# A change to a kernel

A Trainium2 kernel in raw Bass. Each change is traced through the code before it is run; then its result is given, and at the end why.

## The inputs

From the reference program:

~~~python
D_MODEL = 1024
BATCH = 1
SEQ = 256
DEPTH = 4
N_MIXERS = 3
N_MLA = (DEPTH + 2) // 3
N_MOBA = (DEPTH + 1) // 3
N_SSD = DEPTH // 3
NORM_EPS = 1e-6
NEG_INF = -1e30
MAX_POS_OFFSET = 4096
MLA_HEADS = 16
MLA_Q_RANK = 256
MLA_KV_RANK = 256
MLA_NOPE = 128
MLA_ROPE = 64
MLA_V = 128
ROPE_BASE = 10000.0
ATTN_QBLOCK = 128
MOBA_HEADS = 8
MOBA_HEAD_DIM = D_MODEL // MOBA_HEADS
MOBA_BLOCK = 256
MOBA_TOPK = 3
MOBA_QCHUNK = 16
REL_BUCKETS = 32
REL_MAX_DIST = 128
SSD_INNER = 2 * D_MODEL
SSD_HEAD_DIM = 64
SSD_HEADS = SSD_INNER // SSD_HEAD_DIM
SSD_GROUPS = 2
SSD_HEADS_PER_GROUP = SSD_HEADS // SSD_GROUPS
SSD_STATE = 128
SSD_CONV = 4
SSD_CONV_DIM = SSD_INNER + 2 * SSD_GROUPS * SSD_STATE
SSD_IN_DIM = SSD_INNER + SSD_CONV_DIM + SSD_HEADS
SSD_CHUNK = 128
MLP_HIDDEN = 4 * D_MODEL
kernel_name = 'hybrid_mla_moba_ssd_trunk'
~~~

The reference program's inputs, by name, type and shape:

~~~text
x: float32 [1, 256, 1024]
positions: int32 [1, 256]
norm_mix: float32 [4, 1024]
norm_mlp: float32 [4, 1024]
norm_final: float32 [1024]
rel_bias: float32 [32, 8]
mla_w_in: float32 [2, 1024, 576]
mla_q_norm: float32 [2, 256]
mla_w_uq: float32 [2, 256, 3072]
mla_kv_norm: float32 [2, 256]
mla_w_ukv: float32 [2, 256, 4096]
mla_w_o: float32 [2, 2048, 1024]
moba_w_qkv: float32 [1, 1024, 3072]
moba_w_o: float32 [1, 1024, 1024]
ssd_w_in: float32 [1, 1024, 4640]
ssd_conv_w: float32 [1, 4, 2560]
ssd_conv_b: float32 [1, 2560]
ssd_dt_bias: float32 [1, 32]
ssd_a_log: float32 [1, 32]
ssd_d: float32 [1, 32]
ssd_norm: float32 [1, 2048]
ssd_w_out: float32 [1, 2048, 1024]
mlp_w1: float32 [4, 1024, 4096]
mlp_w2: float32 [4, 4096, 1024]
~~~

## The kernel

This version passes the check below. Parts that the changes do not touch are left out, as marked.

~~~python
import math
from contextlib import ExitStack
import numpy as np
import concourse.bass as bass
from concourse import mybir
F32 = mybir.dt.float32
F32R = mybir.dt.float32r
I32 = mybir.dt.int32
ALU = mybir.AluOpType
ACT = mybir.ActivationFunctionType
AX = mybir.AxisListType
P = 128
SEQ = 256
T = SEQ // P
DM = 1024
KD = DM // P
# ... lines 17 to 24 left out
AHEAD = 3
MLA_H, NOPE, ROPE, VD, QR, KVR = 16, 128, 64, 128, 256, 256
MLA_GRP = 4
MLA_SCALE = (NOPE + ROPE) ** -0.5
MOBA_H, MOBA_D = 8, 128
MOBA_SCALE = MOBA_D ** -0.5
BUCKETS, MAX_DIST = 32, 128
SSD_IN, SSD_HD, SSD_H, SSD_G, SSD_N, SSD_CONV = 2048, 64, 32, 2, 128, 4
# ... lines 33 to 51 left out
        half = BUCKETS // 2
# ... lines 53 to 58 left out
class Jobs:
    def __init__(self, bank_ready, bank_free):
        self.bank_ready, self.bank_free = bank_ready, bank_free
        self.at = {}
# ... lines 63 to 65 left out
    def add(self, key, bank=None, ready=None, freed=None):
        b = (self.last + 1) % 4 if bank is None else bank
        self.last = b
        if ready is None:
            self.n_ready[b] += 1
            ready = (self.bank_ready[b], self.n_ready[b])
        if freed is None:
            self.n_free[b] += 1
            freed = (self.bank_free[b], self.n_free[b])
        assert key not in self.at, key
        self.at[key] = (b, ready, freed, self.prev_freed[b])
        self.prev_freed[b] = freed
def build(nc, A, out, stages):
    ctx = ExitStack()
    with ctx:
        def sb(name, shape, dt=F32, c=ctx):
            return c.enter_context(nc.sbuf_tensor(name, shape, dt))
        def sem(name):
            return ctx.enter_context(nc.semaphore(name))
# ... lines 85 to 90 left out
        xn = sb("xn", [P, T, DM])
# ... lines 92 to 94 left out
        ident = sb("ident", [P, P])
        mask = sb("mask", [P, 384])
        junk = sb("junk", [P, DM])
# ... lines 98 to 100 left out
        neghalf = sb("neghalf", [P, 4])
        acc = [[ctx.enter_context(nc.psum_tensor(f"acc{t}{h}", [P, 512], F32)) for h in range(2)] for t in range(T)]
        bank = [ctx.enter_context(nc.psum_tensor(f"bank{b}", [P, 512], F32)) for b in range(4)]
        raw_loaded = [sem(f"raw_loaded{s}") for s in range(SLOTS)]
        w_hi_done = [sem(f"w_hi_done{s}") for s in range(SLOTS)]
        w_split = [sem(f"w_split{s}") for s in range(SLOTS)]
        w_used = [sem(f"w_used{s}") for s in range(SLOTS)]
        bank_ready = [sem(f"bank_ready{b}") for b in range(4)]
        bank_free = [sem(f"bank_free{b}") for b in range(4)]
        ident_loaded = sem("ident_loaded")
        mask_loaded = sem("mask_loaded")
        x_loaded = [sem(f"x_loaded{t}") for t in range(T)]
        x_ready = sem("x_ready")
        gain_loaded = sem("gain_loaded")
        ssq_done = sem("ssq_done")
        ms_done = sem("ms_done")
        rstd_done = sem("rstd_done")
        xn_done = sem("xn_done")
        pool_const = sem("pool_const")
        h_hi_done = sem("h_hi_done")
        acc_done = sem("acc_done")
        relu_done = sem("relu_done")
        usq_done = sem("usq_done")
        uhi_done = sem("uhi_done")
        ulo_done = sem("ulo_done")
        out_stored = sem("out_stored")
        dve_seq = sem("dve_seq")
# ... lines 128 to 137 left out
        drow = sb("drow", [ZT, 2])
        drows = sb("drows", [ZT, 2, SSD_HD])
        scol = sb("scol", [P, P + ZT])
# ... lines 141 to 147 stand in the diff
        with ExitStack() as stage:
            relu = sb("relu", [P, 2, 512], F32, stage)
            rsq = sb("rsq", [P, 2, 512], F32, stage)
            uhi = sb("uhi", [P, 2, 2, SEQ], F32R, stage)
# ... lines 152 to 154 left out
        with ExitStack() as stage:
# ... lines 156 to 174 left out
                ang = sb("ang", [P, 4, T, ROPE // 2], F32, mla)
            bias = sb("bias", [P, MOBA_H, 384], F32, stage)
# ... lines 177 to 208 stand in the diff
        mla_sems = {L: {n: sem(f"{n}_{L}") for n in
                        ("c_ssq_done", "c_ms_done", "c_rstd_done", "cn_done", "c_hi_done", "kp_done", "q_roped")}
                    for kind, L, i in stages if kind == "mla"}
        rope_loaded = sem("rope_loaded")
        qkvg_loaded = sem("qkvg_loaded")
        ang_done = sem("ang_done")
        sin_done = sem("sin_done")
        bias_dram = nc.dram_tensor("bias_rows", (MOBA_H, P, 384), F32, kind="Internal").ap()
        rel_loaded = sem("rel_loaded")
        brow_stored = sem("brow_stored")
        bias_loaded = sem("bias_loaded")
        units, first = [], {}
        def unit(key, a, b, *srcs):
            first[key] = len(units)
            units.append((a, b, srcs))
        def rows(w, lo, hi):
            return w[lo:hi, :].rearrange("(k p) n -> p k n", p=P)
        def cols(w, lo, hi):
            return w[:, lo:hi].rearrange("(k p) n -> p k n", p=P)
        def used(key):
            return w_used[first[key] % SLOTS], first[key] // SLOTS + 1
        jobs = Jobs(bank_ready, bank_free)
# ... lines 231 to 243 left out
        def plan_attn(L, heads, piece, w_o):
            for h in range(heads + 1):
# ... lines 246 to 251 left out
                    jobs.add(("O", L, h - 1))
                last = heads // 2 - 1
# ... lines 254 to 260 stand in the diff
                     cols(A["mla_w_uq"][i], MLA_GRP * (NOPE + ROPE) * g, MLA_GRP * (NOPE + ROPE) * (g + 1)))
                jobs.add(("qpe", L, g))
# ... lines 263 to 302 left out
        def plan_ssd(L):
            w = A["ssd_w_in"][0]
# ... lines 305 to 341 stand in the diff
        stage_unit = {}
        for j, (kind, L, i) in enumerate(stages):
# ... lines 344 to 354 left out
        for j, (kind, L, i) in enumerate(stages):
# ... lines 356 to 368 left out
        def open_job(te, key):
            b, _, _, before = jobs.at[key]
            if before:
                te.wait_ge(*before)
            return bank[b]
        def job_ready(eng, key):
            eng.wait_ge(*jobs.at[key][1])
            return bank[jobs.at[key][0]]
        def ready(key):
            return jobs.at[key][1][0]
        def freed(key):
            return jobs.at[key][2][0]
        def job_copied(eng, key):
            eng.wait_ge(*jobs.at[key][2])
        split_to = {"act": 0, "dve": 0}
        def act_splits(act, key, ahead=AHEAD):
            while split_to["act"] < min(first.get(key, key) + ahead + 1, len(units)):
                n = split_to["act"]
                s, k = n % SLOTS, n // SLOTS
                e = units[n][0] * units[n][1]
                act.wait_ge(raw_loaded[s], raw_count[n])
                if k:
                    act.wait_ge(w_used[s], k)
                nc.scalar.activation(whi[:, s, :e], raw[:, s, :e], ACT.Copy).then_inc(w_hi_done[s], 1)
                split_to["act"] += 1
        def dve_splits(dve, key, ahead=AHEAD):
            while split_to["dve"] < min(first.get(key, key) + ahead + 1, len(units)):
                n = split_to["dve"]
                s, k = n % SLOTS, n // SLOTS
                e = units[n][0] * units[n][1]
                dve.wait_ge(w_hi_done[s], k + 1)
                nc.vector.tensor_tensor(wlo[:, s, :e], raw[:, s, :e], whi[:, s, :e].bitcast(F32),
                                        ALU.subtract).then_inc(w_split[s], 1)
                split_to["dve"] += 1
        dve_count = [0]
        def link(dve, ins):
            dve_count[0] += 1
            ins.then_inc(dve_seq, 1)
            dve.wait_ge(dve_seq, dve_count[0])
# ... lines 408 to 413 left out
        def tok(t):
            return slice(t * P, (t + 1) * P)
# ... lines 416 to 510 left out
        def pe_tr(te, j, t, halves=(0, 1)):
# ... lines 512 to 518 left out
        def tile_ready(te, j, t, halves=(0, 1)):
# ... lines 520 to 529 left out
        def pe_channels(te, ps, key, width, parts=None):
# ... lines 531 to 576 left out
        def pe_out(te, key, lhs, first_unit, last_unit, tiles=range(T)):
# ... lines 578 to 584 left out
        def pe_out_last(te, keys, lhs, lhs_ready, j, begun=False):
# ... lines 586 to 628 left out
        acc_rounds, rounds = {}, 0
        for j, (kind, L, i) in enumerate(stages):
# ... lines 631 to 679 left out
        for kind, L, i in stages:
# ... lines 681 to 963 left out
        def dve_mla(dve, j, L, i):
# ... lines 965 to 981 left out
            for t in range(T):
                src = ps[:, t * ROPE:(t + 1) * ROPE].unsqueeze(1)
# ... lines 984 to 1021 left out
        def act_moba_piece(act, L, h):
# ... lines 1023 to 1032 left out
            nc.scalar.activation(kT[:, h % 2, 0, :], ps[:, SEQ:2 * SEQ], ACT.Copy).then_inc(freed(key), 1)
# ... lines 1034 to 1052 left out
        def pe_bias(te):
# ... lines 1054 to 1056 left out
            nc.tensor.matmul(ps[0:MOBA_H, 0:384], relx[:], onehot[:], start=True, stop=True).then_inc(ready("bias"), 1)
        def dve_bias(dve):
            ps = job_ready(dve, "bias")
            nc.vector.tensor_copy(biasrow[:], ps[0:MOBA_H, 0:384]).then_inc(freed("bias"), 1)
        def pool_bias_store(pool):
            job_copied(pool, "bias")
            pool.dma_start(bias_dram, biasrow[:].unsqueeze(1).to_broadcast([MOBA_H, P, 384])).then_inc(brow_stored, 16)
        def pool_bias_load(pool, j):
            pool.wait_ge(brow_stored, 16)
            wait_x(pool, j, T - 1)
            for dst, off, n in ((bias[:, :, P:3 * P], P - 1, 2 * P), (bias[:, :, 0:P], 2 * P - 1, P)):
# ... lines 1068 to 1073 stand in the diff
                pe_channels(te, open_job(te, key), key, units[first[key]][1])
            pe_first_channels(te, j, ["dt", ("cv", 0)])
            te.wait_ge(ssd_loaded, 96)
            te.wait_ge(drows_done, 1)
            ps = open_job(te, "scol")
# ... lines 1079 to 1093 stand in the diff
                    te.wait_ge(silu_done, 2)
                    ps = open_job(te, "cb")
                    for g in range(SSD_G):
                        for c in range(T):
                            i = g * T + c
# ... lines 1099 to 1157 stand in the diff
                    te.wait_ge(glo_done, n + 1)
# ... lines 1159 to 1165 stand in the diff
            v = dtv[0:SSD_H]
            act_splits(act, "dt")
            act.wait_ge(ssd_loaded, 96)
            nc.scalar.activation(headc[:, 2:3], headc[:, 1:2], ACT.Exp).then_inc(da_done, 1)
            act.wait_ge(dt_abs, 1)
            nc.scalar.activation(v[:, EXP, :], v[:, U, :], ACT.Exp, scale=-1.0).then_inc(dt_exp, 1)
            act.wait_ge(dt_u, 1)
            nc.scalar.activation(v[:, LN, :], v[:, U, :], ACT.Ln).then_inc(dt_ln, 1)
            ps = job_ready(act, "scol")
            nc.scalar.activation(scol[:, 0:116], ps[:, 0:116], ACT.Copy)
# ... lines 1176 to 1184 stand in the diff
                s = n % 2
                if n >= 2:
                    act.wait_ge(silu_done, n - 1)
                nc.scalar.activation(cvin[:, s, :, SSD_CONV - 1:], ps[:].rearrange("p (i n) -> p i n", i=2), ACT.Copy)
                for i in range(2):
                    tile = 16 + 2 * n + i if n < 2 else 2 * (n - 2) + i
                    ins = nc.scalar.activation(cacc[:, s, i, :], ps[:, i * SEQ:(i + 1) * SEQ], ACT.Identity,
                                               bias=scol[:, 80 + tile:81 + tile], scale=scol[:, 60 + tile:61 + tile])
# ... lines 1193 to 1220 stand in the diff
                for i in range(2):
# ... lines 1222 to 1256 stand in the diff
            nc.vector.tensor_copy(drows[:], drow[:].unsqueeze(2).to_broadcast([ZT, 2, SSD_HD])).then_inc(drows_done, 1)
            nc.vector.memset(cvin[:, :, :, 0:SSD_CONV - 1], 0.0)
            dve_splits(dve, "dt")
            ps = job_ready(dve, "dt")
            nc.vector.tensor_scalar(v[:, DT, :], ps[0:SSD_H, 0:SEQ], headc[:, 0:1], None, ALU.add).then_inc(freed("dt"), 1)
# ... lines 1262 to 1272 left out
            link(dve, nc.vector.tensor_tensor(v[:, LN, :], v[:, LN, :], v[:, DEC, :], ALU.add))
            link(dve, nc.vector.tensor_tensor(v[:, LN, :], v[:, LN, :], v[:, DD, :], ALU.mult))
            link(dve, nc.vector.tensor_tensor(v[:, LN, :], v[:, LN, :], v[:, EXP, :], ALU.mult))
            nc.vector.scalar_tensor_tensor(out=v[:, DTO, :], in0=v[:, DT, :], scalar=0.0, in1=v[:, LN, :], op0=ALU.max,
# ... lines 1277 to 1287 stand in the diff
                s = n % 2
                for tap in range(SSD_CONV - 2, -1, -1):
                    for i in range(2):
                        tile = 16 + 2 * n + i if n < 2 else 2 * (n - 2) + i
                        ins = nc.vector.scalar_tensor_tensor(out=cacc[:, s, i, :], in0=cvin[:, s, i, tap:tap + SEQ],
                                                             scalar=scol[:, 20 * tap + tile:20 * tap + tile + 1],
                                                             in1=cacc[:, s, i, :], op0=ALU.mult, op1=ALU.add)
                    if tap:
                        link(dve, ins)
                ins.then_inc(conv_done, 1)
            def diffs(q):
# ... lines 1299 to 1328 stand in the diff
                    tile = 2 * n + i
# ... lines 1330 to 1337 stand in the diff
                dve.wait_ge(ghi_done, n + 1)
                for i in range(2):
                    ins = nc.vector.scalar_tensor_tensor(out=glo[:, n % 2, i, :], in0=gy[:, n % 2, i, :],
                                                         scalar=scol[:, 100 + 2 * n + i:101 + 2 * n + i],
                                                         in1=ghi[:, n % 2, i, :].bitcast(F32), op0=ALU.mult,
                                                         op1=ALU.subtract)
                ins.then_inc(glo_done, 1)
            def mean_square(g):
# ... lines 1346 to 1447 stand in the diff
            for t in range(T):
                ins = nc.vector.tensor_scalar(ang[:, 0, t, :], invf[:], pos_f[:, t:t + 1], None, ALU.mult)
            link(dve, ins)
# ... lines 1451 to 1461 left out
        def act_angles(act):
            act.wait_ge(ang_done, 1)
            nc.scalar.activation(csn[:, :, 1, 0, :], ang[:, 2], ACT.Sin, scale=-1.0).then_inc(sin_done, 1)
# ... lines 1465 to 1469 left out
        def _(sp):
            def gains(j):
# ... lines 1472 to 1475 left out
                if j == NN - 1:
                    src = A["norm_final"].unsqueeze(0)
                else:
                    kind, L, _ = stages[j]
                    src = A["norm_mlp" if kind == "mlp" else "norm_mix"][L:L + 1, :]
                sp.dma_start(gbc[:], src.to_broadcast([P, DM])).then_inc(gain_loaded, 16)
            sp.dma_start(x[:, 0, :], A["x"][0, tok(0), :]).then_inc(x_loaded[0], 16)
# ... lines 1483 to 1485 left out
            for n, (a, b, srcs) in enumerate(units):
# ... lines 1487 to 1494 left out
                for i, src in enumerate(srcs):
                    dst = raw[:, s, :a * b].rearrange("p (a b) -> p a b", a=a)[:, :, i * w:(i + 1) * w]
# ... lines 1497 to 1610 left out
~~~

## The check

Each version is built for the chip and then run in the instruction-level simulator with its race detector on. The run must end, and the outputs must be finite and agree with the reference within bounds. A version can fail by a data race, a semaphore race, a deadlock, NaN or inf, wrong values, a read of memory that it has not written, or a refusal by the build. The simulator fills memory that was never written with NaN and refuses most reads of bytes that still belong to an earlier tile.

## Change 1, to the kernel above

~~~diff
--- before.py
+++ after.py
@@ -141,7 +141,7 @@
         upper = sb("upper", [P, P])
         ones = sb("ones", [P, 1])
         headc = sb("headc", [SSD_H, 4])
-        tokv = sb("tokv", [P, 6, SSD_H])
+        tokv = sb("tokv", [P, 5, SSD_H])
         g_ms = sb("g_ms", [P, SSD_G, T])
         g_rstd = sb("g_rstd", [P, SSD_G, T])
         kp = sb("kp", [P, T, 4, ROPE])
@@ -177,32 +177,32 @@
         dtv = xn[:].rearrange("p t (a n) -> p (t a) n", n=SEQ)
         xdt = xn[:, 0, :].rearrange("p (c n) -> p c n", c=T)
         dxdt = xn[:, 1, 0:512]
-        prevT = xn[:, 1, 512:1024]
-        y_sb = junk[:].rearrange("p (c n) -> p c n", c=T)
+        cross = junk[:].rearrange("p (h n) -> p h n", h=8)
         with ExitStack() as stage:
             xsT = sb("xsT", [P, ZT, SEQ], F32, stage)
             BT = sb("BT", [P, SSD_G, SEQ], F32, stage)
             CT = sb("CT", [P, SSD_G, SEQ], F32, stage)
-            Btok = sb("Btok", [P, SSD_G, P], F32, stage)
+            cbx = sb("cbx", [P, SSD_G, P], F32, stage)
             cbm = sb("cbm", [P, SSD_G, T, P], F32, stage)
             dec = sb("dec", [P, 4, 8, P], F32, stage)
             with ExitStack() as conv_stage:
                 cvin = sb("cvin", [P, 2, 2, SEQ + SSD_CONV - 1], F32, conv_stage)
                 cacc = sb("cacc", [P, 2, 2, SEQ], F32, conv_stage)
+            ghi = sb("ghi", [P, 2, 2, SEQ], F32R, stage)
+            glo = sb("glo", [P, 2, 2, SEQ], F32R, stage)
+            gsq = sb("gsq", [P, 512], F32, stage)
+            gss = [xn[:, 1, 512:1024], sb("gss", [P, 512], F32, stage)[:]]
             gy = sb("gy", [P, 2, 2, SEQ], F32, stage)
             sz = sb("sz", [P, 2, 2, SEQ], F32, stage)
-            gsq = sb("gsq", [P, 512], F32, stage)
-            gss = sb("gss", [P, 512], F32, stage)
-            ghi = sb("ghi", [P, 2, 2, SEQ], F32R, stage)
-            glo = sb("glo", [P, 2, 2, SEQ], F32R, stage)
         acs_dram = nc.dram_tensor("acs_rows", (SSD_H, SEQ), F32, kind="Internal").ap()
         if "ssd" in kinds:
             (ssd_loaded, upper_loaded, acs_stored, dt_abs, dt_exp, dt_u, dt_ln, dt_out, da_done, acs_done, dec_io,
              drows_done, conv_done, silu_done, dec_diff, dec_exp, dec_ready, dx_done, g_done, gsq_done, gadd_done,
-             ghi_done, glo_done, gms_done, grstd_done, ssd_half, tokv_done) = (sem(n) for n in (
+             ghi_done, glo_done, gms_done, grstd_done, ssd_half, tokv_done, cross_loaded, cross_exp,
+             cross_ready) = (sem(n) for n in (
                  "ssd_loaded upper_loaded acs_stored dt_abs dt_exp dt_u dt_ln dt_out da_done acs_done dec_io "
                  "drows_done conv_done silu_done dec_diff dec_exp dec_ready dx_done g_done gsq_done gadd_done "
-                 "ghi_done glo_done gms_done grstd_done ssd_half tokv_done").split())
+                 "ghi_done glo_done gms_done grstd_done ssd_half tokv_done cross_loaded cross_exp cross_ready").split())
             dec_loaded = [sem(f"dec_loaded{b}") for b in range(4)]
         at_sems = {L: {n: sem(f"{n}_{L}") for n in ("scores_masked", "exp_done", "probs_normed", "o_hi_done")}
                    for kind, L, i in stages if kind in ("mla", "moba")}
@@ -254,7 +254,7 @@
                 for p in [(h - 4) // 2] if 4 <= h < heads and h % 2 == 0 else [last - 1, last] if h == heads else []:
                     unit(("wo", L, p), 2, DM, rows(w_o, 2 * P * p, 2 * P * (p + 1)))
                 step_unit[L, h] = len(units) - 1
-        out_units = {0: [], 1: [0, 1], 2: [2, 3], 3: [], 4: [4, 5, 6, 7]}
+        out_units = {0: [], 1: [0, 1], 2: [2, 3], 3: [4, 5, 6, 7]}
         def plan_mla_piece(L, i, g, q):
             if q == 0:
                 unit(("uq", L, g), 2, MLA_GRP * (NOPE + ROPE),
@@ -305,37 +305,38 @@
             dt_col = SSD_IN + SSD_XBC
             unit("dt", KD, SSD_H, cols(w, dt_col, dt_col + SSD_H))
             jobs.add("dt", ready=used("dt"))
+            def gate_unit(n, bank=None):
+                unit(("z", n), KD, 256, cols(w, 256 * n, 256 * (n + 1)))
+                jobs.add(("z", n), bank, ready=used(("z", n)))
+            def turned_inputs(q):
+                jobs.add(("xT", q, 0), 2)
+                jobs.add(("xT", q, 1), 3)
             for n in range(10):
                 c = SSD_IN + (SSD_IN + 256 * n if n < 2 else 256 * (n - 2))
                 unit(("cv", n), KD, 256, cols(w, c, c + 256))
-                jobs.add(("cv", n), ready=used(("cv", n)))
+                jobs.add(("cv", n), {8: 1, 9: 2}.get(n), ready=used(("cv", n)))
                 if n == 0:
                     jobs.add("scol")
                 if n == 4:
                     jobs.add("tokv")
                     jobs.add("cb")
-                    jobs.add("Btok")
-            for q in range(5):
-                if q < 4:
-                    jobs.add(("xT", q, 0))
-                    jobs.add(("xT", q, 1))
+                    jobs.add("cbx")
+                if n in (5, 7):
+                    gate_unit((n - 5) // 2)
+                if n == 7:
+                    turned_inputs(0)
+            for q in range(4):
                 if q:
-                    jobs.add(("yT", q - 1, 0))
-                    jobs.add(("yT", q - 1, 1))
-                if q < 4:
-                    for u in range(2):
-                        n = 2 * q + u
-                        unit(("z", n), KD, 256, cols(w, 256 * n, 256 * (n + 1)))
-                        jobs.add(("z", n), ready=used(("z", n)))
-                        if u == 0:
-                            jobs.add(("st", q))
-                    jobs.add(("yd", q, 0))
-                    jobs.add(("yo", q))
-                    jobs.add(("yd", q, 1))
-                if q in (2, 4):
-                    jobs.add(("ss", q // 2 - 1))
+                    gate_unit(2 * q, 2)
+                    gate_unit(2 * q + 1, 3)
+                jobs.add(("y", 2 * q), 0)
+                jobs.add(("y", 2 * q + 1), 1)
+                if q < 3:
+                    turned_inputs(q + 1)
                 for n in out_units[q]:
                     unit(("so", L, n), 2, DM, rows(A["ssd_w_out"][0], 256 * n, 256 * (n + 1)))
+                if q >= 2:
+                    jobs.add(("ss", q - 2), 3)
         bias_in_mla = "moba" in kinds and kinds[0] == "mla"
         if "moba" in kinds and not bias_in_mla:
             jobs.add("bias")
@@ -1068,6 +1069,11 @@
                 src = bass.AP(bias_dram.tensor, off, [[383, P], [P * 384, MOBA_H], [1, n]])
                 pool.dma_start(dst, src).then_inc(bias_loaded, 16)
         DT, EXP, U, LN, DD, DEC, DTO, ACS = range(8)
+        so_of = {L: {n: ("so", L, n) for n in range(8)} for kind, L, i in stages if kind == "ssd"}
+        split_early, split_late = {}, {}
+        for so in so_of.values():
+            split_early = {1: so[1], 2: ("z", 5), 3: ("z", 7)}
+            split_late = {1: ("z", 5), 2: so[3], 3: so[5]}
         def pe_ssd(te, j, L):
             def proj(key):
                 wait_unit(te, key)
@@ -1079,15 +1085,47 @@
             nc.tensor.transpose(ps[:, 0:116], crows[0:116, :], ident[0:116, 0:116])
             nc.tensor.transpose(ps[:, P:P + ZT], drows[:].rearrange("p a b -> p (a b)"),
                                 ident[0:ZT, 0:ZT]).then_inc(ready("scol"), 1)
+            def scan(n):
+                q = n // 2
+                ps = open_job(te, ("y", n))
+                for i in range(2):
+                    hh = [4 * (n % 2) + 2 * i + a for a in range(2)]
+                    ch = [slice(h * SSD_HD, (h + 1) * SSD_HD) for h in hh]
+                    dst = [ps[a * SSD_HD:(a + 1) * SSD_HD, i * SEQ:(i + 1) * SEQ] for a in range(2)]
+                    for a in range(2):
+                        nc.tensor.matmul(dst[a][:, tok(0)], xdt[:, 0, ch[a]], dec[:, (2 * q) % 4, hh[a], :],
+                                         start=True, stop=True)
+                    for a in range(2):
+                        nc.tensor.matmul(dst[a][:, tok(1)], xdt[:, 1, ch[a]], dec[:, (2 * q + 1) % 4, hh[a], :],
+                                         start=True, stop=False)
+                    for a in range(2):
+                        mm = nc.tensor.matmul(dst[a][:, tok(1)], dxdt[:, ch[a]], cross[:, hh[a], :],
+                                              start=False, stop=True)
+                mm.then_inc(ready(("y", n)), 1)
+            def turn_inputs(q):
+                te.wait_ge(silu_done, 2 + 2 * q + 2)
+                for c in range(T):
+                    ps = open_job(te, ("xT", q, c))
+                    for i in range(4):
+                        mm = nc.tensor.transpose(ps[:, i * P:(i + 1) * P], xsT[:, 4 * q + i, tok(c)], ident[:])
+                    mm.then_inc(ready(("xT", q, c)), 1)
+            def sums(g):
+                te.wait_ge(gadd_done, 3 * (g + 1))
+                ps = open_job(te, ("ss", g))
+                for t in range(T):
+                    for i in range(2):
+                        mm = nc.tensor.matmul(ps[:, t:t + 1], gss[g][:, i * SEQ + t * P:i * SEQ + (t + 1) * P],
+                                              ones[:, 0:1], start=i == 0, stop=i == 1)
+                mm.then_inc(ready(("ss", g)), 1)
             for n in range(10):
                 if n:
                     proj(("cv", n))
                 if n == 4:
                     te.wait_ge(dt_out, 1)
                     te.wait_ge(acs_done, 1)
-                    te.wait_ge(dec_io, 2)
+                    te.wait_ge(dec_io, 1)
                     ps = open_job(te, "tokv")
-                    for i, (row, c) in enumerate(((DTO, 0), (DTO, 1), (ACS, 0), (ACS, 1), (DEC, 0), (DEC, 1))):
+                    for i, (row, c) in enumerate(((DTO, 0), (DTO, 1), (ACS, 0), (ACS, 1), (DEC, 0))):
                         mm = nc.tensor.transpose(ps[:, i * SSD_H:(i + 1) * SSD_H], dtv[0:SSD_H, row, tok(c)],
                                                  ident[0:SSD_H, 0:SSD_H])
                     mm.then_inc(ready("tokv"), 1)
@@ -1099,59 +1137,28 @@
                             mm = nc.tensor.matmul(ps[:, i * P:(i + 1) * P], BT[:, g, tok(c)], CT[:, g, tok(c)],
                                                   start=True, stop=True)
                     mm.then_inc(ready("cb"), 1)
-                    ps = open_job(te, "Btok")
+                    ps = open_job(te, "cbx")
                     for g in range(SSD_G):
-                        mm = nc.tensor.transpose(ps[:, g * P:(g + 1) * P], BT[:, g, tok(0)], ident[:])
-                    mm.then_inc(ready("Btok"), 1)
-            job_copied(te, "Btok")
-            def ydiag(q, c):
-                te.wait_ge(dec_ready, 2 * q + c + 1)
-                job_copied(te, ("xT", q, c))
-                ps = open_job(te, ("yd", q, c))
-                for hh in range(8):
-                    mm = nc.tensor.matmul(ps[:, hh * SSD_HD:(hh + 1) * SSD_HD], dec[:, (2 * q + c) % 4, hh, :],
-                                          xdt[:, c, hh * SSD_HD:(hh + 1) * SSD_HD], start=True, stop=True)
-                mm.then_inc(ready(("yd", q, c)), 1)
-            def sums(g):
-                te.wait_ge(gadd_done, 4 * (g + 1))
-                ps = open_job(te, ("ss", g))
-                for t in range(T):
-                    for i in range(2):
-                        mm = nc.tensor.matmul(ps[:, t:t + 1], gss[:, i * SEQ + t * P:i * SEQ + (t + 1) * P],
-                                              ones[:, 0:1], start=i == 0, stop=i == 1)
-                mm.then_inc(ready(("ss", g)), 1)
-            for q in range(5):
-                if q < 4:
-                    te.wait_ge(silu_done, 2 + 2 * q + 2)
-                    for c in range(T):
-                        ps = open_job(te, ("xT", q, c))
-                        for i in range(4):
-                            mm = nc.tensor.transpose(ps[:, i * P:(i + 1) * P], xsT[:, 4 * q + i, tok(c)], ident[:])
-                        mm.then_inc(ready(("xT", q, c)), 1)
+                        mm = nc.tensor.matmul(ps[:, g * P:(g + 1) * P], BT[:, g, tok(0)], CT[:, g, tok(1)],
+                                              start=True, stop=True)
+                    mm.then_inc(ready("cbx"), 1)
+                if n in (5, 7):
+                    proj(("z", (n - 5) // 2))
+                if n == 7:
+                    turn_inputs(0)
+            for q in range(4):
                 if q:
-                    job_copied(te, ("yd", q - 1, 0))
-                    job_copied(te, ("yd", q - 1, 1))
-                    for u in range(2):
-                        ps = open_job(te, ("yT", q - 1, u))
-                        for i in range(2):
-                            for c in range(T):
-                                mm = nc.tensor.transpose(ps[:, i * SEQ + c * P:i * SEQ + (c + 1) * P],
-                                                         y_sb[:, c, (2 * u + i) * P:(2 * u + i + 1) * P], ident[:])
-                        mm.then_inc(ready(("yT", q - 1, u)), 1)
-                if q < 4:
                     proj(("z", 2 * q))
-                    te.wait_ge(dx_done, q + 1)
-                    ps = open_job(te, ("st", q))
-                    nc.tensor.matmul(ps[:], Btok[:, q // 2, :], dxdt, start=True, stop=True).then_inc(ready(("st", q)), 1)
                     proj(("z", 2 * q + 1))
-                    job_copied(te, ("st", q))
-                    ydiag(q, 0)
-                    ps = open_job(te, ("yo", q))
-                    nc.tensor.matmul(ps[:], CT[:, q // 2, tok(1)], prevT, start=True,
-                                     stop=True).then_inc(ready(("yo", q)), 1)
-                    ydiag(q, 1)
-                if q == 2:
-                    sums(0)
+                job_copied(te, ("xT", q, 0))
+                job_copied(te, ("xT", q, 1))
+                te.wait_ge(dx_done, q + 1)
+                te.wait_ge(dec_ready, 2 * (q + 1))
+                te.wait_ge(cross_ready, q + 1)
+                scan(2 * q)
+                scan(2 * q + 1)
+                if q < 3:
+                    turn_inputs(q + 1)
                 for n in out_units[q]:
                     if n >= 6:
                         break
@@ -1159,7 +1166,8 @@
                     if n == 4:
                         te.wait_ge(ssd_half, 2 * T)
                     pe_out(te, ("so", L, n), (ghi[:, n % 2], glo[:, n % 2]), n % 4 == 0, n % 4 == 3)
-            sums(1)
+                if q >= 2:
+                    sums(q - 2)
             pe_out_last(te, [("so", L, n) for n in (6, 7)], [(ghi[:, n % 2], glo[:, n % 2]) for n in (6, 7)],
                         [[(glo_done, n + 1)] for n in (6, 7)], j)
         def act_ssd(act, j, L):
@@ -1176,9 +1184,27 @@
             nc.scalar.activation(scol[:, P:P + ZT], ps[:, P:P + ZT], ACT.Copy).then_inc(freed("scol"), 1)
             job_copied(act, "scol")
             dst = [BT, CT] + [xsT[:, 2 * n:2 * n + 2, :] for n in range(ZT // 2)]
+            def decays(q):
+                for c in range(T):
+                    b = (2 * q + c) % 4
+                    act.wait_ge(dec_diff, 2 * q + c + 1)
+                    for hh in range(8):
+                        ins = nc.scalar.activation(dec[:, b, hh, :], dec[:, b, hh, :], ACT.Exp, scale=-1.0,
+                                                   bias=tokv[:, 2 + c, 8 * q + hh:8 * q + hh + 1])
+                    ins.then_inc(dec_exp, 1)
+            def cross_decay(q):
+                act.wait_ge(cross_loaded, 16 * (q + 1))
+                nc.scalar.activation(cross, cross, ACT.Exp, scale=-1.0).then_inc(cross_exp, 1)
             def silu(n):
                 act.wait_ge(conv_done, n + 1)
                 nc.scalar.activation(dst[n][:] if n < 2 else dst[n], cacc[:, n % 2], ACT.Silu).then_inc(silu_done, 1)
+            def gate_silu(n):
+                act_splits(act, ("z", n), AHEAD if n < 2 else 0)
+                ps = job_ready(act, ("z", n))
+                if n >= 2:
+                    act.wait_ge(g_done, n - 1)
+                nc.scalar.activation(sz[:, n % 2].rearrange("p a b -> p (a b)"), ps[:],
+                                     ACT.Silu).then_inc(freed(("z", n)), 1)
             for n in range(10):
                 act_splits(act, ("cv", n))
                 ps = job_ready(act, ("cv", n))
@@ -1193,28 +1219,26 @@
                 ins.then_inc(freed(("cv", n)), 1)
                 if n == 1:
                     act.wait_ge(acs_done, 1)
-                    for i in range(2):
-                        ins = nc.scalar.activation(v[:, DEC, tok(i)], v[:, ACS, tok(i)], ACT.Exp,
-                                                   bias=v[:, ACS, P - 1:P] if i == 0 else 0.0,
-                                                   scale=-1.0 if i == 0 else 1.0).then_inc(dec_io, 1)
+                    nc.scalar.activation(v[:, DEC, tok(0)], v[:, DEC, tok(0)], ACT.Exp).then_inc(dec_io, 1)
                 if n:
                     silu(n - 1)
                 if n == 4:
-                    ps = job_ready(act, "Btok")
-                    nc.scalar.activation(Btok[:].rearrange("p a b -> p (a b)"), ps[:, 0:SSD_G * P],
-                                         ACT.Copy).then_inc(freed("Btok"), 1)
+                    ps = job_ready(act, "cbx")
+                    nc.scalar.activation(cbx[:].rearrange("p a b -> p (a b)"), ps[:, 0:SSD_G * P],
+                                         ACT.Copy).then_inc(freed("cbx"), 1)
+                if n in (5, 7):
+                    gate_silu((n - 5) // 2)
+                if n == 5:
+                    decays(0)
+                    cross_decay(0)
             silu(9)
             act.wait_ge(silu_done, 10)
-            def decays(q):
-                for c in range(T):
-                    b = (2 * q + c) % 4
-                    act.wait_ge(dec_diff, 2 * q + c + 1)
-                    nc.scalar.activation(dec[:, b], dec[:, b], ACT.Exp).then_inc(dec_exp, 1)
             def gate_square(n):
                 act.wait_ge(g_done, n + 1)
-                if n:
-                    act.wait_ge(gadd_done, n)
-                nc.scalar.activation(gsq[:], gy[:, n % 2].rearrange("p a b -> p (a b)"), ACT.Square).then_inc(gsq_done, 1)
+                if n % 4 > 1:
+                    act.wait_ge(gadd_done, n - 1 - n // 4)
+                nc.scalar.activation(gsq[:] if n % 4 else gss[n // 4], gy[:, n % 2].rearrange("p a b -> p (a b)"),
+                                     ACT.Square).then_inc(gsq_done, 1)
             def gate_hi(n):
                 if n >= 2:
                     act.wait_ge(*used(("so", L, n - 2)))
@@ -1222,35 +1246,20 @@
                     ins = nc.scalar.activation(ghi[:, n % 2, i, :], gy[:, n % 2, i, :], ACT.Copy,
                                                scale=scol[:, 100 + 2 * n + i:101 + 2 * n + i])
                 ins.then_inc(ghi_done, 1)
-            decays(0)
-            for q in range(5):
-                if 0 < q < 4:
-                    for n in (2 * q - 2, 2 * q - 1):
-                        gate_square(n)
-                        gate_hi(n)
-                if q == 4:
-                    gate_square(6)
-                    gate_square(7)
-                    act_splits(act, ("so", L, 4))
-                    gate_hi(6)
-                    gate_hi(7)
+            decays(1)
+            for q in range(1, 5):
+                for n in (2 * q - 2, 2 * q - 1):
+                    gate_square(n)
+                    gate_hi(n)
                 if q < 4:
-                    for u in range(2):
-                        n = 2 * q + u
-                        act_splits(act, ("z", n), AHEAD - 1)
-                        ps = job_ready(act, ("z", n))
-                        nc.scalar.activation(sz[:, n % 2].rearrange("p a b -> p (a b)"), ps[:],
-                                             ACT.Silu).then_inc(freed(("z", n)), 1)
-                        if u == 0:
-                            ps = job_ready(act, ("st", q))
-                            nc.scalar.activation(prevT, ps[:], ACT.Copy).then_inc(freed(("st", q)), 1)
-                    ps = job_ready(act, ("yd", q, 0))
-                    nc.scalar.activation(y_sb[:, 0, :], ps[:], ACT.Copy).then_inc(freed(("yd", q, 0)), 1)
-                    act_splits(act, ("z", 2 * q + 1))
-                if q < 3:
-                    decays(q + 1)
-                for n in out_units[q]:
-                    act_splits(act, ("so", L, n), AHEAD - 1)
+                    cross_decay(q)
+                    if q < 3:
+                        decays(q + 1)
+                    act_splits(act, split_early[q], 0)
+                    gate_silu(2 * q)
+                    gate_silu(2 * q + 1)
+                    act_splits(act, split_late[q], 0)
+            act_splits(act, ("so", L, 7), AHEAD - 1)
         def dve_ssd(dve, j, L):
             v = dtv[0:SSD_H]
             dve.wait_ge(ssd_loaded, 96)
@@ -1277,11 +1286,13 @@
                                            op1=ALU.add).then_inc(dt_out, 1)
             dve.wait_ge(dt_out, 1)
             dve.wait_ge(da_done, 1)
-            link(dve, nc.vector.tensor_scalar(v[:, DD, :], v[:, DTO, :], headc[:, 2:3], -1.0, ALU.mult, ALU.mult))
+            link(dve, nc.vector.tensor_scalar(v[:, DD, :], v[:, DTO, :], headc[:, 2:3], None, ALU.mult))
             for c in range(T):
                 ins = nc.vector.tensor_tensor_scan(v[:, ACS, tok(c)], ones[0:SSD_H, :].to_broadcast([SSD_H, P]), v[:, DD, tok(c)], 0.0, ALU.mult,
                                                    ALU.add)
-            ins.then_inc(acs_done, 1)
+            link(dve, ins)
+            nc.vector.tensor_scalar(v[:, DEC, tok(0)], v[:, ACS, tok(0)], v[:, ACS, P - 1:P], None,
+                                    ALU.subtract).then_inc(acs_done, 1)
             def conv(n):
                 dve_splits(dve, ("cv", n))
                 job_copied(dve, ("cv", n))
@@ -1299,30 +1310,66 @@
                 for c in range(T):
                     b = (2 * q + c) % 4
                     dve.wait_ge(dec_loaded[b], 16 * (q // 2 + 1))
-                    for hh in range(8):
-                        ins = nc.vector.tensor_scalar(dec[:, b, hh, :], dec[:, b, hh, :],
-                                                      tokv[:, 2 + c, 8 * q + hh:8 * q + hh + 1], 0.0, ALU.subtract,
-                                                      ALU.min)
-                    ins.then_inc(dec_diff, 1)
+                    nc.vector.tensor_tensor(dec[:, b], dec[:, b],
+                                            tokv[:, 2 + c, 8 * q:8 * q + 8].unsqueeze(2).to_broadcast([P, 8, P]),
+                                            ALU.max).then_inc(dec_diff, 1)
             def decay_cb(q, c):
                 b = (2 * q + c) % 4
                 dve.wait_ge(dec_exp, 2 * q + c + 1)
                 nc.vector.tensor_tensor(dec[:, b], dec[:, b], cbm[:, q // 2, c, :].unsqueeze(1).to_broadcast([P, 8, P]),
                                         ALU.mult).then_inc(dec_ready, 1)
+            def cross_cb(q):
+                dve.wait_ge(cross_exp, q + 1)
+                nc.vector.tensor_tensor(cross, cross, cbx[:, q // 2, :].unsqueeze(1).to_broadcast([P, 8, P]),
+                                        ALU.mult).then_inc(cross_ready, 1)
+            def scaled_inputs(q):
+                hs = slice(8 * q, 8 * q + 8)
+                if q:
+                    dve.wait_ge(*jobs.at["y", 2 * q - 1][1])
+                for c in range(T):
+                    ps = job_ready(dve, ("xT", q, c))
+                    nc.vector.tensor_tensor(xdt[:, c, :].rearrange("p (h d) -> p h d", h=8),
+                                            ps[:].rearrange("p (h d) -> p h d", h=8),
+                                            tokv[:, c, hs].unsqueeze(2).to_broadcast([P, 8, SSD_HD]),
+                                            ALU.mult).then_inc(freed(("xT", q, c)), 1)
+                job_copied(dve, ("xT", q, 0))
+                nc.vector.tensor_tensor(dxdt.rearrange("p (h d) -> p h d", h=8),
+                                        xdt[:, 0, :].rearrange("p (h d) -> p h d", h=8),
+                                        tokv[:, 4, hs].unsqueeze(2).to_broadcast([P, 8, SSD_HD]),
+                                        ALU.mult).then_inc(dx_done, 1)
+            def gate_sum(n):
+                g = n // 4
+                if n % 4 == 0:
+                    return
+                dve.wait_ge(gsq_done, n + 1)
+                if n % 4 > 1:
+                    dve.wait_ge(gadd_done, n - 1 - g)
+                nc.vector.tensor_tensor(gss[g], gss[g], gsq[:], ALU.add).then_inc(gadd_done, 1)
             for n in range(10):
                 conv(n)
                 if n == 4:
                     ps = job_ready(dve, "tokv")
                     nc.vector.tensor_copy(tokv[:].rearrange("p a b -> p (a b)"),
-                                          ps[:, 0:6 * SSD_H]).then_inc(freed("tokv"), 1)
+                                          ps[:, 0:5 * SSD_H]).then_inc(freed("tokv"), 1)
                     job_copied(dve, "tokv")
                     dve.wait_ge(upper_loaded, 16)
                     ps = job_ready(dve, "cb")
                     nc.vector.tensor_tensor(cbm[:].rearrange("p g c l -> p (g c) l"), ps[:].rearrange("p (a l) -> p a l", a=4),
                                             upper[:].unsqueeze(1).to_broadcast([P, 4, P]), ALU.mult).then_inc(freed("cb"), 1)
-            job_copied(dve, "cb")
+                if n in (4, 6):
+                    diffs((n - 4) // 2)
+                if n in (5, 7):
+                    dve_splits(dve, ("z", (n - 5) // 2))
+                if n == 7:
+                    job_copied(dve, "cb")
+                    job_copied(dve, "cbx")
+                    decay_cb(0, 0)
+                    decay_cb(0, 1)
+                    cross_cb(0)
+                if n == 8:
+                    scaled_inputs(0)
             def gate(n):
-                ps = job_ready(dve, ("yT", n // 2, n % 2))
+                ps = job_ready(dve, ("y", n))
                 if n >= 2:
                     dve.wait_ge(glo_done, n - 1)
                 for i in range(2):
@@ -1330,8 +1377,8 @@
                     ins = nc.vector.scalar_tensor_tensor(out=gy[:, n % 2, i, :], in0=xsT[:, tile, :],
                                                          scalar=scol[:, P + tile:P + tile + 1],
                                                          in1=ps[:, i * SEQ:(i + 1) * SEQ], op0=ALU.mult, op1=ALU.add)
-                ins.then_inc(freed(("yT", n // 2, n % 2)), 1)
-                job_copied(dve, ("yT", n // 2, n % 2))
+                ins.then_inc(freed(("y", n)), 1)
+                job_copied(dve, ("y", n))
                 job_copied(dve, ("z", n))
                 nc.vector.tensor_tensor(gy[:, n % 2], gy[:, n % 2], sz[:, n % 2], ALU.mult).then_inc(g_done, 1)
             def gate_lo(n):
@@ -1346,102 +1393,72 @@
                 ps = job_ready(dve, ("ss", g))
                 nc.vector.tensor_scalar(g_ms[:, g, :], ps[:, 0:T], SSD_G / SSD_IN, EPS, ALU.mult,
                                         ALU.add).then_inc(freed(("ss", g)), 1)
-            for q in range(5):
+            def half_residual():
+                dve.wait_ge(grstd_done, 1)
+                for t in range(T):
+                    if t == 0:
+                        dve.wait_ge(acc_done, acc_rounds[j])
+                    else:
+                        dve.wait_ge(*used(("so", L, 3)))
+                    for half in range(2):
+                        c = slice(512 * half, 512 * half + 512)
+                        nc.vector.scalar_tensor_tensor(out=x[:, t, c], in0=acc[t][half][:],
+                                                       scalar=g_rstd[:, 0, t:t + 1], in1=x[:, t, c], op0=ALU.mult,
+                                                       op1=ALU.add).then_inc(ssd_half, 1)
+            for q in range(1, 5):
                 if q < 4:
-                    hs = slice(8 * q, 8 * q + 8)
-                    if q:
-                        dve.wait_ge(dx_done, q)
-                    for c in range(T):
-                        ps = job_ready(dve, ("xT", q, c))
-                        nc.vector.tensor_tensor(xdt[:, c, :].rearrange("p (h d) -> p h d", h=8),
-                                                ps[:].rearrange("p (h d) -> p h d", h=8),
-                                                tokv[:, c, hs].unsqueeze(2).to_broadcast([P, 8, SSD_HD]),
-                                                ALU.mult).then_inc(freed(("xT", q, c)), 1)
-                if q:
-                    gate(2 * q - 2)
-                    gate(2 * q - 1)
+                    scaled_inputs(q)
+                for n in (2 * q - 2, 2 * q - 1):
+                    gate(n)
+                if q == 1:
+                    decay_cb(1, 0)
+                    decay_cb(1, 1)
+                for n in (2 * q - 2, 2 * q - 1):
+                    gate_sum(n)
+                    gate_lo(n)
                 if q < 4:
-                    job_copied(dve, ("xT", q, 0))
-                    nc.vector.tensor_tensor(dxdt.rearrange("p (h d) -> p h d", h=8),
-                                            xdt[:, 0, :].rearrange("p (h d) -> p h d", h=8),
-                                            tokv[:, 4, hs].unsqueeze(2).to_broadcast([P, 8, SSD_HD]),
-                                            ALU.mult).then_inc(dx_done, 1)
-                if q == 0:
-                    diffs(0)
-                    decay_cb(0, 0)
-                    decay_cb(0, 1)
-                if q == 4:
-                    dve_splits(dve, ("so", L, 4))
-                if q:
-                    gate_lo(2 * q - 2)
-                    gate_lo(2 * q - 1)
-                if q == 3:
-                    dve.wait_ge(grstd_done, 1)
-                    for t in range(T):
-                        if t == 0:
-                            dve.wait_ge(acc_done, acc_rounds[j])
-                        else:
-                            dve.wait_ge(*used(("so", L, 3)))
-                        for half in range(2):
-                            c = slice(512 * half, 512 * half + 512)
-                            nc.vector.scalar_tensor_tensor(out=x[:, t, c], in0=acc[t][half][:],
-                                                           scalar=g_rstd[:, 0, t:t + 1], in1=x[:, t, c], op0=ALU.mult,
-                                                           op1=ALU.add).then_inc(ssd_half, 1)
-                if q < 4:
-                    dve_splits(dve, ("z", 2 * q), AHEAD - 1)
-                    dve_splits(dve, ("z", 2 * q + 1), AHEAD - 1)
                     if q < 3:
                         diffs(q + 1)
-                    ps = job_ready(dve, ("yo", q))
-                    nc.vector.tensor_tensor(y_sb[:, 1, :].rearrange("p (h d) -> p h d", h=8),
-                                            ps[:].rearrange("p (h d) -> p h d", h=8),
-                                            tokv[:, 5, hs].unsqueeze(2).to_broadcast([P, 8, SSD_HD]),
-                                            ALU.mult).then_inc(freed(("yo", q)), 1)
-                    job_copied(dve, ("yo", q))
-                    ps = job_ready(dve, ("yd", q, 1))
-                    nc.vector.tensor_tensor(y_sb[:, 1, :], ps[:], y_sb[:, 1, :], ALU.add).then_inc(freed(("yd", q, 1)), 1)
+                    cross_cb(q)
                     if q < 3:
                         decay_cb(q + 1, 0)
                         decay_cb(q + 1, 1)
-                    dve_splits(dve, ("z", 2 * q + 1))
-                if q == 2:
-                    mean_square(0)
-                if q == 4:
-                    mean_square(1)
-                for n in out_units[q]:
-                    dve_splits(dve, ("so", L, n), AHEAD - 1)
-                if q == 4:
-                    dve.wait_ge(grstd_done, 2)
+                    dve_splits(dve, split_early[q], 0)
+                    if q == 3:
+                        mean_square(0)
+                        half_residual()
+                    dve_splits(dve, split_late[q], 0)
+            dve_splits(dve, ("so", L, 7), 0)
+            mean_square(1)
+            dve_splits(dve, ("so", L, 7), AHEAD - 1)
+            dve.wait_ge(grstd_done, 2)
             dve.wait_ge(ssd_half, 2 * T)
         def pool_ssd(pool, j, L):
             def load(q):
                 for c in range(T):
                     b = (2 * q + c) % 4
                     if q >= 2:
-                        pool.wait_ge(*jobs.at["yd", q - 2, c][1])
+                        pool.wait_ge(*jobs.at["y", 2 * q - 3][1])
                     src = acs_dram[8 * q:8 * q + 8, tok(c)].unsqueeze(0).to_broadcast([P, 8, P])
                     pool.dma_start(dec[:, b], src).then_inc(dec_loaded[b], 16)
+            def load_cross(q):
+                if q:
+                    pool.wait_ge(*jobs.at["y", 2 * q - 1][1])
+                src = acs_dram[8 * q:8 * q + 8, tok(1)].unsqueeze(0).to_broadcast([P, 8, P])
+                pool.dma_start(cross, src).then_inc(cross_loaded, 16)
             pool.wait_ge(acs_done, 1)
             pool.dma_start(acs_dram, dtv[0:SSD_H, ACS, :]).then_inc(acs_stored, 16)
             pool.wait_ge(acs_stored, 16)
             load(0)
+            load_cross(0)
             load(1)
-            for n in range(8):
-                g = n // 4
-                pool.wait_ge(gsq_done, n + 1)
-                if n % 4:
-                    pool.wait_ge(gadd_done, n)
-                    nc.gpsimd.tensor_tensor(gss[:], gss[:], gsq[:], ALU.add).then_inc(gadd_done, 1)
-                else:
-                    if g:
-                        pool.wait_ge(*jobs.at["ss", 0][1])
-                    nc.gpsimd.tensor_copy(gss[:], gsq[:]).then_inc(gadd_done, 1)
-                if n in (1, 3):
-                    load(n // 2 + 2)
-                if n == 7 or n == 3:
-                    pool.wait_ge(*jobs.at["ss", g][2])
-                    pool.wait_ge(gadd_done, n + 1)
-                    nc.gpsimd.tensor_tensor(g_rstd[:, g, :], g_ms[:, g, :], neghalf[:, 0:T], ALU.pow).then_inc(grstd_done, 1)
+            for q in range(1, 4):
+                load_cross(q)
+                if q < 3:
+                    load(q + 1)
+            for g in range(SSD_G):
+                pool.wait_ge(*jobs.at["ss", g][2])
+                nc.gpsimd.tensor_tensor(g_rstd[:, g, :], g_ms[:, g, :], neghalf[:, 0:T], ALU.pow).then_inc(grstd_done, 1)
         def dve_angles(dve):
             dve.wait_ge(rope_loaded, 32)
             link(dve, nc.vector.tensor_copy(pos_f[:], pos_i[:]))
~~~

### Trace

1. Hunks in order.
   - `tokv` shrinks to 5 rows.
   - `prevT` and `y_sb` go. `cross` views `junk`; `cbx` replaces `Btok`.
   - The buffers after `conv_stage` are reordered, and `gss[0]` becomes `xn[:, 1, 512:1024]`.
   - Semaphores `cross_loaded`, `cross_exp` and `cross_ready` are added.
   - `out_units` and the job plan change: y in banks 0/1; z and xT in 2/3; ss in 3; cv8 and cv9 in 1 and 2.
   - PE gets `scan`, which writes y already transposed.
   - ACT gets `decays` with a bias, `cross_decay`, `gate_silu` and new split points.
   - DVE flips the sign of ACS, computes DEC, uses `max`, and takes over the gate sums.
   - Pool keeps only loads and the `pow`.

2. Algebra of the decays. `DD = DTO * headc[:, 2:3]` is now positive, so ACS' = -ACS. DEC = exp(ACS'[s] - ACS'[127]), which equals the old exp(ACS[127] - ACS[s]). `dec = max(ACS'[l], ACS'[s])`, then exp(-dec + ACS'[s]), is exp(min(0, ACS[l] - ACS[s])), the old value. `cross` = exp(-ACS'[t]) times `cbx[s, t]`, with s in chunk 0 and t in chunk 1. The product `dxdt[s, d]` with `cross[s, t]` summed over s is the old state term. Equal.

3. Layout. For n=3, i=1, a=1: hh = 4+2+1 = 7, columns 448:512 of `xdt`, output partitions 64:128, columns 256:512. The global head is 8+7=15, so channels 960:1024, tile 7 = 2n+i. `gate` reads `xsT[:, 7]` and the same columns. The start partitions 0 and 64 are legal column tiles.

4. Does a `start=True` break an open group in one bank? The order per i is: tok(0) for a=0,1; tok(1) start for a=0,1; tok(1) accumulate for a=0,1. The Trainium skill's PSUM page gives the zero region as bank × written quadrants. a=0 touches quadrants 0-1 and a=1 touches 2-3, so a=1's start leaves a=0's bits alone. Each tok(1) group closes before i=1 starts. Sound.

5. Aliases in `xn`. Second-half rows: DD, DEC under `dxdt`; DTO, ACS under `gss[0]`. `scaled_inputs(0)` comes after `job_ready(dve, "tokv")`, which follows PE's reads of DTO, ACS and DEC. The DMA reading ACS ends at `acs_stored` 16, before `load(0)`, so before `dec_ready`, y0 and `g_done` 1, on which `gate_square(0)` waits. ACS is linked before DEC's subtract increments `acs_done`. ACT then exponentiates DEC, and PE waits `dec_io` 1. Ordered.

6. `cross` in `junk`: the first load follows `acs_done`, which descends from the norm, whose output feeds dt. Load q waits for y(2q-1), the last reader. ACT waits 16(q+1), DVE q+1, PE q+1. No two loads overlap.

7. Stack overlap. `cvin` is 4144 B and `cacc` 4096 B, 8240 in all. `ghi` and `glo` take 8192 and `gsq` starts there, overlapping the end of `cacc`. `gss[1]`, `gy` and `sz` start at 10240 or above, so `sz` written at n=5 is clear of conv buffers. ACT writes `ghi` and `gsq` after `silu_done` 10; `glo` waits for `ghi_done`. The byte total of these buffers is unchanged.

8. Gate sums. `gadd_done` after n=1,2,3 is 1,2,3; after 5,6,7 it is 4,5,6. `gate_square(2)` waits 1, (3) 2, (6) 4, (7) 5: each is the previous reader of `gsq`. `gate_square(5)` has no gadd wait; could it overwrite `gsq` under `gate_sum(3)`? It waits `g_done` 6, raised by a later DVE instruction; the skill calls the VectorE queue strict FIFO, so the earlier read is finished. `gate_sum(2)` waits 1 and (6) waits 4 for their own read-after-write. `sums` waits 3 and 6. Closed.

9. Conv loop and banks. PE's cv9 needs bank 2 freed by xT(0,0), which DVE frees at n=8 after `conv(8)`. That needs only cv8 in bank 1, copied by ACT. xT(0,*) needs `silu_done` 4, reached in ACT's n=4 trip. At n=5 ACT needs z0, which PE issues right after cv5, and dec_diff 2, from DVE's n=4 trip. DVE's n=7 needs `dec_exp` 2 and `cross_exp` 1 from n=5. No cycle.

10. Weight slots. Units from dt=0: cv5=6, z0=7, cv7=9, z1=10, cv8=11, cv9=12, z2=13, z3=14, so0=15, so1=16, z4=17, z5=18, so2=19, so3=20, z6=21, z7=22, so4..so7=23..26. `SLOTS` is left out; `AHEAD`=3 needs at least 4, so 4 is the strictest. n=9: split 15 needs 11 used. early[1]=16 needs 12; late[1]=18 needs 14, used once z3 is ready. late[2]=20 needs 16, implied by z5 ready. early[3]=22 needs 18; late[3]=24 needs 20, implied by z7. The final split to 28 needs 24, already awaited by `gate_hi(7)`. DVE follows the same sequence.

11. Trip q=1: DVE waits y1, then xT(1,*), whose transposes follow `scan(1)`. Gates 0 and 1 feed ACT; then `cross_decay(1)` and `decays(2)`, whose loads wait y1. PE's z2 and z3 wait xT(1,*) freed, and `scan(2)` waits dec_ready 4 and cross_ready 2. It advances.

12. Last trips. `sums(0)` takes bank 3 after xT(3,1) is freed, in DVE's q=3 start, which needs y5 and then xT(3,*) ready. Pool reaches g=0 after `load_cross(3)`, waiting y5. so4 waits `ssd_half` 4; late[3] follows it on DVE. `gate_hi(6)` waits so4 and `gate_hi(7)` so5, both before `sums(1)` on PE. z7 is freed by `gate_silu(7)`. No cycle.

13. Reuse. `gate` n≥2 waits glo_done n-1, which follows the square and hi reads. `gate_silu` waits g_done n-1. `load(2)` waits y1 and `load(3)` y3, the last readers of those `dec` buffers. `xsT` is reached through `silu_done` on PE. Each holds.

14. Weighing: no step ended in a fault. The riskiest new access is the `gsq` overwrite at n=5, closed by `act.wait_ge(g_done, n + 1)` behind DVE's FIFO; the interleaved accumulation in `scan` is closed by quadrants. The residual risk is in left-out lines such as `SLOTS`. The forecast is a pass.

Verdict before the run: it passes the check (chance of passing: 87 in 100).

### Result

The version passed the check. It also gave the right result on a Trainium2 chip.

## Why change 1 passed

A near version produced NaN or inf:

~~~text
NonfiniteError: dt.float32@dec_set:[[4096, 128], [1, 128]]_acted has 130 nonfinite elements, 0.79345703125%
~~~

From that version to this one (the hunks that bear on the fault; 5 others are left out):

~~~diff
--- before.py
+++ after.py
@@ -1188,12 +1188,12 @@
                 for c in range(T):
                     b = (2 * q + c) % 4
-                    act.wait_ge(dec_loaded[b], 16 * (q // 2 + 1))
+                    act.wait_ge(dec_diff, 2 * q + c + 1)
                     for hh in range(8):
-                        ins = nc.scalar.activation(dec[:, b, hh, :], dec[:, b, hh, :], ACT.Exp,
+                        ins = nc.scalar.activation(dec[:, b, hh, :], dec[:, b, hh, :], ACT.Exp, scale=-1.0,
                                                    bias=tokv[:, 2 + c, 8 * q + hh:8 * q + hh + 1])
                     ins.then_inc(dec_exp, 1)
             def cross_decay(q):
                 act.wait_ge(cross_loaded, 16 * (q + 1))
-                nc.scalar.activation(cross, cross, ACT.Exp).then_inc(cross_exp, 1)
+                nc.scalar.activation(cross, cross, ACT.Exp, scale=-1.0).then_inc(cross_exp, 1)
             def silu(n):
                 act.wait_ge(conv_done, n + 1)
@@ -1288,9 +1287,11 @@
             dve.wait_ge(dt_out, 1)
             dve.wait_ge(da_done, 1)
-            link(dve, nc.vector.tensor_scalar(v[:, DD, :], v[:, DTO, :], headc[:, 2:3], -1.0, ALU.mult, ALU.mult))
+            link(dve, nc.vector.tensor_scalar(v[:, DD, :], v[:, DTO, :], headc[:, 2:3], None, ALU.mult))
             for c in range(T):
                 ins = nc.vector.tensor_tensor_scan(v[:, ACS, tok(c)], ones[0:SSD_H, :].to_broadcast([SSD_H, P]), v[:, DD, tok(c)], 0.0, ALU.mult,
                                                    ALU.add)
-            ins.then_inc(acs_done, 1)
+            link(dve, ins)
+            nc.vector.tensor_scalar(v[:, DEC, tok(0)], v[:, ACS, tok(0)], v[:, ACS, P - 1:P], None,
+                                    ALU.subtract).then_inc(acs_done, 1)
             def conv(n):
                 dve_splits(dve, ("cv", n))
@@ -1306,10 +1307,16 @@
                         link(dve, ins)
                 ins.then_inc(conv_done, 1)
+            def diffs(q):
+                for c in range(T):
+                    b = (2 * q + c) % 4
+                    dve.wait_ge(dec_loaded[b], 16 * (q // 2 + 1))
+                    nc.vector.tensor_tensor(dec[:, b], dec[:, b],
+                                            tokv[:, 2 + c, 8 * q:8 * q + 8].unsqueeze(2).to_broadcast([P, 8, P]),
+                                            ALU.max).then_inc(dec_diff, 1)
             def decay_cb(q, c):
                 b = (2 * q + c) % 4
                 dve.wait_ge(dec_exp, 2 * q + c + 1)
-                nc.vector.scalar_tensor_tensor(out=dec[:, b], in0=dec[:, b], scalar=1.0,
-                                               in1=cbm[:, q // 2, c, :].unsqueeze(1).to_broadcast([P, 8, P]),
-                                               op0=ALU.min, op1=ALU.mult).then_inc(dec_ready, 1)
+                nc.vector.tensor_tensor(dec[:, b], dec[:, b], cbm[:, q // 2, c, :].unsqueeze(1).to_broadcast([P, 8, P]),
+                                        ALU.mult).then_inc(dec_ready, 1)
             def cross_cb(q):
                 dve.wait_ge(cross_exp, q + 1)
@@ -1343,8 +1350,6 @@
                 if n == 4:
                     ps = job_ready(dve, "tokv")
-                    nc.vector.tensor_copy(tokv[:].rearrange("p a b -> p (a b)")[:, 0:2 * SSD_H], ps[:, 0:2 * SSD_H])
-                    nc.vector.tensor_copy(tokv[:, 4, :], ps[:, 4 * SSD_H:5 * SSD_H])
-                    nc.vector.tensor_scalar(tokv[:].rearrange("p a b -> p (a b)")[:, 2 * SSD_H:4 * SSD_H],
-                                            ps[:, 2 * SSD_H:4 * SSD_H], -1.0, None, ALU.mult).then_inc(freed("tokv"), 1)
+                    nc.vector.tensor_copy(tokv[:].rearrange("p a b -> p (a b)"),
+                                          ps[:, 0:5 * SSD_H]).then_inc(freed("tokv"), 1)
                     job_copied(dve, "tokv")
                     dve.wait_ge(upper_loaded, 16)
@@ -1352,4 +1357,6 @@
                     nc.vector.tensor_tensor(cbm[:].rearrange("p g c l -> p (g c) l"), ps[:].rearrange("p (a l) -> p a l", a=4),
                                             upper[:].unsqueeze(1).to_broadcast([P, 4, P]), ALU.mult).then_inc(freed("cb"), 1)
+                if n in (4, 6):
+                    diffs((n - 4) // 2)
                 if n in (5, 7):
                     dve_splits(dve, ("z", (n - 5) // 2))
~~~

The place most likely to break is the exponential over all 128 × 128 pairs of positions in a chunk, including pairs that `upper` later removes. In those pairs the raw difference of cumulative sums has the wrong sign and can be large.

The passing version bounds it first. ACS is a non-negative cumulative sum, `diffs` takes `ALU.max` of the loaded row with `tokv[:, 2 + c, ...]`, and ACT computes `ACT.Exp, scale=-1.0` with that same token value as `bias`. The exponent is `-max(a_l, a_s) + a_s`, never above zero. `act.wait_ge(dec_diff, 2 * q + c + 1)` puts the bound before the exponential.

In `decays` the near version waited only for `dec_loaded[b]`, exponentiated the unclamped difference and applied `op0=ALU.min` with 1.0 afterwards in `decay_cb`. Its message names a `dec` access of 128 × 128 elements ending in `_acted`, with 130 nonfinite: 130 / 16384 = 0.79345703125%. That fits ACT's output overflowing fp32 to infinity for the most distant masked pairs. The exact head is not named. The later `min` would turn an infinity into 1, but the check rejects nonfinite values on the way. That rule comes from the stated check and the message. What the near version gives on a chip was not run.

The trace in hindsight. The forecast was right. Step 2 decided it: it derived `exp(min(0, ACS[l] - ACS[s]))`, which is the bound that matters. It used this only as equality with the old value and never asked whether the exponential could overflow, and step 14 named the `gsq` overwrite as the riskiest access instead. Step 1 simplifies: `gate_unit` pins z to banks 2 and 3 only from z2 on and leaves z0 and z1 to the rotation, and Pool also still stores ACS to `acs_dram`. Step 10 rested on the left-out value of `SLOTS` and took four as the strictest case; the pass shows that the real value does not deadlock. The pass and the chip result also bear out the quadrant argument of step 4 and the bank order of steps 9 and 12 as built.

To carry over. When a change moves a clamp across an exponential whose masked entries are still computed, check the largest exponent over all entries before the mask: a clamp after the exponential does not keep the intermediate finite.
